# A change to a kernel

A Trainium2 kernel in raw Bass. Each change is traced through the code before it is run; then its result is given, and at the end why.

## The inputs

From the reference program:

~~~python
D_MODEL = 1024
BATCH = 1
SEQ = 512
DEPTH = 2
N_MIXERS = 2
PLE_DIM = 256
ATT_HEADS = 16
ATT_HEAD_DIM = 64
ATT_WIDTH = ATT_HEADS * ATT_HEAD_DIM
QUERY_BLOCK = 128
REC_HEADS = 8
REC_KEY_DIM = 128
REC_VAL_DIM = 128
REC_WIDTH = REC_HEADS * REC_KEY_DIM
REC_VWIDTH = REC_HEADS * REC_VAL_DIM
CHUNK = 64
N_ATT_LAYERS = (DEPTH + 1) // 2
N_REC_LAYERS = DEPTH // 2
EPS = 1e-6
DEPTH_2 = 1
GRID_W = 64
F32 = jnp.float32
HY_WIDTH = D_MODEL // 4
NA_HEAD_DIM = 64
NA_WIDTH = D_MODEL // 2
NA_HEADS = NA_WIDTH // NA_HEAD_DIM
POOL_WIDTH = D_MODEL // 4
POOL_WINDOWS = (2, 4, 8, 16)
POOL_GROUPS = len(POOL_WINDOWS)
POOL_GROUP_DIM = POOL_WIDTH // POOL_GROUPS
IN_WIDTH = 3 * HY_WIDTH + 3 * NA_WIDTH + POOL_WIDTH
SHORT_CONV = 3
FILTER_EMB = 33
FILTER_BANDS = (FILTER_EMB - 1) // 2
FILTER_HIDDEN = 64
DECAY_FAST = 0.3
DECAY_SLOW = 1.5
DECAY_TARGET = 1e-2
NA_KH_MAX = 8
NA_KW = 16
N_EXPERTS = 16
EC_CAPACITY = 2
EXPERT_FF = 2 * D_MODEL
_drawn_inputs = setup_inputs
def setup_inputs(seed=0):
    out = dict(first_inputs(seed))
    for name, value in second_inputs(seed + 1).items():
        if name != "x":
            out[name + "_2"] = value
    return out
def setup_inputs(seed=0):
    import zlib
    import numpy as np
    out = dict(_drawn_inputs(seed))
    spreads = {}
    factors = {'norm1_g_2': 3.758,
     'hy_short_b_2': 5.734,
     'hy_f_b1_2': 7.269,
     'hy_f_b2_2': 6.978,
     'hy_f_freq_2': 8.0,
     'na_rpb_2': 8.0,
     'mix_norm_g_2': 5.281,
     'norm2_g_2': 6.831,
     'final_g_2': 2.952}
    for name, (base, spread) in spreads.items():
        noise = np.random.default_rng([zlib.crc32(name.encode()), seed]).standard_normal(out[name].shape)
        drawn = base * np.exp(spread * noise) if base else spread * noise
        out[name] = __import__('jax').numpy.asarray(drawn.astype(out[name].dtype))
    for name, factor in factors.items():
        out[name] = (out[name] * factor).astype(out[name].dtype)
    return out
~~~

## The kernel

This version passes the check below. Parts that the changes do not touch are left out, as marked.

~~~python
from contextlib import ExitStack
import numpy as np
import concourse.bass as bass
from concourse import mybir
F32 = mybir.dt.float32
I32 = mybir.dt.int32
ALU = mybir.AluOpType
ACT = mybir.ActivationFunctionType
AX = mybir.AxisListType.X
P = 128
T = 512
TT = T // P
# ... lines 13 to 22 left out
CAP = 64
# ... lines 24 to 32 left out
def constants():
    ident = np.eye(P, dtype=np.float32)
# ... lines 35 to 47 left out
    table = np.concatenate([ident, causal, reset, window, slots, slot], axis=1)
# ... lines 49 to 89 left out
    def bank(self, name):
        return self.banks[self.index[name] % len(self.banks)]
    def nth(self, name):
        return self.index[name] + 1
    def drained(self, name):
        return self.drain_sem[self.reader[name]], self.rank[name]
# ... lines 96 to 121 left out
def psum_jobs():
# ... lines 123 to 231 left out
    def out2(i, half):
        for g in (0, 2, 1):
            yield ("out2", i, half, g), "dve"
# ... lines 235 to 266 left out
    yield from out2(0, 0)
    yield ("stat",), "act"
    yield from out2(0, 1)
    yield from out2(1, 0)
    yield from rows(("u", 3, 0), "dve", "act")
    yield from out2(1, 1)
    yield ("router", 0), "dve"
    yield from out2(2, 0)
    yield ("spread", 0), "act"
    yield from rows(("u", 3, 1), "dve", "act")
    yield from out2(2, 1)
    yield ("router", 1), "dve"
    yield ("out2", 3, 0, 0), "dve"
    yield from rows(("u", 3, 2), "dve", "act")
    for g in (2, 1):
        yield ("out2", 3, 0, g), "dve"
    yield ("spread", 1), "act"
    yield ("router", 2), "dve"
    for g in (0, 2):
        yield ("out2", 3, 1, g), "dve"
    yield ("spread", 2), "act"
    yield ("out2", 3, 1, 1), "dve"
# ... lines 289 to 335 left out
def two_blocks(nc, a, out):
    ctx = ExitStack()
    with ctx:
# ... lines 339 to 426 left out
        WIN = 80
        tab = sb("tab", P + T + T + WIN + CAP + 1)
        hT[NE - 2] = tab[:, P:P + 1024].rearrange("p (a b) -> p a b", a=16)
        ident, causal, reset = tab[:, 0:P], tab[:, P:P + T], tab[:, P + T:P + 2 * T]
        tile_T = tab[:, P:P + D].rearrange("p (k t) -> p k t", k=KT)
        window, slots = tab[:, P + 2 * T:P + 2 * T + WIN], tab[:, P + 2 * T + WIN:P + 2 * T + WIN + CAP]
        slot_of = tab[:, P + 2 * T + WIN + CAP:P + 2 * T + WIN + CAP + 1]
# ... lines 434 to 466 left out
        poolw = sb("poolw", 2 * P)
        fw = sb("fw", 64 + 64)
        banks = [ctx.enter_context(nc.psum_tensor(f"bank{n}", [P, T], F32)) for n in range(8)]
        filled, by_act, by_dve = sem("filled"), sem("drained_act"), sem("drained_dve")
        led = Ledger(list(psum_jobs()), banks, by_act, by_dve)
        nth, drained = led.nth, led.drained
# ... lines 473 to 481 left out
        def slab(name, src, kt, n, at, after, follows=None):
# ... lines 483 to 492 left out
        def half_slabs(tag, w, places, after, c0=0, follows=None):
# ... lines 494 to 541 left out
        slab(("count",), rows_of(a["inv_count"]), 2, T, 45584, ("u", 2, 3, 1))
# ... lines 543 to 545 left out
        slab(("out2", 0), w_cols(a["w_out_2"], 0, 512), KT, 512, 24576, ("cols", EARLY + 1, "d"))
        for n in range(2):
            slab(("inverse", n), rows_of(a["inverse"][n]), 2, T, 4096 + 1024 * n, ("cols", EARLY + 3, "d"))
        slab(("out2", 1), w_cols(a["w_out_2"], 512, 512), KT, 512, 20480, ("cols", EARLY + 3, "d"))
# ... lines 550 to 628 left out
        def _(sp):
# ... lines 630 to 676 left out
            for n in (0, 1, 2, 3, 7, 4, 5, 6, *range(WRING, len(EXPERT_SLABS))):
# ... lines 678 to 685 left out
                elif n == 4:
                    sp.wait_ge(filled, nth(("out2", 3, 0, 1)))
                elif n == 5:
                    sp.wait_ge(filled, nth(("out2", 3, 1, 1)))
# ... lines 690 to 723 left out
        def _(pool):
# ... lines 725 to 745 left out
            pool.dma_start(tab[:, P:], a["table"][:, P:]).then_inc(tab_loaded, 16)
# ... lines 747 to 749 left out
            pool.memset(poolw[:, :], 0.0).then_inc(poolw_zero, 1)
            pool.wait_ge(poolw_zero, 1)
            for g in range(4):
                r0 = 64 * (g % 2)
                pool.dma_start(poolw[r0:r0 + 64, P * (g // 2) + r0:P * (g // 2) + r0 + 64],
# ... lines 755 to 918 left out
        def _(pe):
# ... lines 920 to 923 left out
            def tile_transposes(tag, i, src):
                for half in range(2):
                    bank = job_bank((*tag, i, half))
                    for k in range(4):
                        c = P * (4 * half + k)
                        mm = pe.transpose(bank[:, P * k:P * k + P], src[:, c:c + P], ident)
# ... lines 930 to 1112 left out
            def head_transposes(h):
                pe.wait_ge(probs_scaled, h + 1)
                for j in range(TT):
                    bank = job_bank(("pt0", h, j))
                    for i in range(j, TT):
                        mm = pe.transpose(bank[:, P * (i - j):P * (i - j) + P],
                                          cut(prob0[h % 2] + tri[i] + P * j, P), ident)
# ... lines 1120 to 1177 left out
            def head_turned(h):
                pe.wait_ge(head_scaled, h + 1)
                bank = job_bank(("t1", h))
                for c in range(TT):
                    mm = pe.transpose(bank[:, P * c:P * c + P], onorm[:, c, :], ident)
# ... lines 1183 to 1186 left out
            for h in range(RH):
# ... lines 1188 to 1203 left out
                for c in range(TT - 1):
                    mm = pe.transpose(bank[:, P * c:P * c + P], kd1[:, P * c:P * c + P], ident)
# ... lines 1206 to 1269 left out
            def pair_transposes(m):
                for n in range(2):
# ... lines 1272 to 1275 left out
                    for at, s, c in ((0, 0, 64), (128, 1, 0), (256, 1, 128), (384, 2, 0)):
                        mm = pe.transpose(bank[:, at:at + P], strips[s][:, c:c + P], ident)
                    mm.then_inc(filled, 1)
                    bank = job_bank(("pt2", h, 1))
                    pe.transpose(bank[:, 0:P], strips[2][:, 128:256], ident)
                    pe.transpose(bank[:, P:2 * P], strips[3][:, 0:P], ident)
                    pe.transpose(bank[0:64, 2 * P:3 * P], strips[0][:, 0:64], ident)
                    pe.transpose(bank[0:64, 3 * P:4 * P], strips[3][:, 128:192], ident).then_inc(filled, 1)
# ... lines 1284 to 1311 left out
            pe.wait_ge(fsum, 1)
            for j in range(2):
                for part in range(2):
                    spectrum("H", j, part, lambda i, part: fh[:, i, 256 * part:256 * part + 256])
            pe.wait_ge(z_ready, 2)
            for i in range(TT):
                bank = job_bank(("zt", i))
                for m in range(2):
                    mm = pe.transpose(bank[:, P * m:P * m + P], hy[:, 2 + m, 256 * (i // 2) + i % 2:256 * (i // 2) + 256:2], ident)
                mm.then_inc(filled, 1)
            pe.wait_ge(*drained(("zt", 3)))
            for j in range(2):
                for part in range(2):
                    spectrum("Z", j, part, lambda i, part: zrow[:, i, :])
            pair_scores(0)
            for m in range(1, NH // 2 + 1):
                if m < NH // 2:
                    columns_early(EARLY + m)
                    columns_late(EARLY + m)
                else:
                    pe.wait_ge(pool_ready, 4)
                    pe.wait_ge(poolw_loaded, 64)
                    for n in range(2):
                        bank = job_bank(("pooled", n))
                        pe.matmul(bank[:, :], poolw[:, P * n:P * n + P], pdiff[:, n, :], start=True, stop=True).then_inc(filled, 1)
                    pe.wait_ge(prod_ready, 1)
                    for n in range(2):
                        bank = job_bank(("conv", n))
                        inverse = [need_slab(pe, ("inverse", part)) for part in range(2)]
                        for odd in range(2):
                            c = slice(256 * odd, 256 * odd + 256)
                            for part, src in ((0, zrow), (1, tmp2)):
                                for j in range(2):
                                    mm = pe.matmul(bank[:, c], src[:, 2 * odd + j, P * n:P * n + P], inverse[part][:, j, c],
                                                   start=(part == 0 and j == 0), stop=(part == 1 and j == 1))
                        mm.then_inc(filled, 1)
                pair_transposes(m - 1)
                if m < NH // 2:
                    pair_scores(m)
                pair_values2(m - 1)
            def out_group2(i, half, g, ks):
                w = need_slab(pe, ("out2", half))
                bank = job_bank(("out2", i, half, g))
                for k in ks:
                    mm = pe.matmul(bank[:, :], mixT2[:, k, P * i:P * i + P], w[:, k, :], start=(k == ks[0]), stop=(k == ks[-1]))
                mm.then_inc(filled, 1)
            out_groups = ((0, (0, 1)), (2, (6, 7)), (1, (2, 3, 4, 5)))
            def out_rows2(i, half):
                for g, ks in out_groups:
                    out_group2(i, half, g, ks)
            def rows_turned(i):
                pe.wait_ge(*drained(("out2", i, 1, 1)))
                tile_transposes(("u", 3), i, H[:, i, :])
            def router(i, ks):
                if ks[0] == 0:
                    tile_done(("u", 3), i)
                    if i == 0:
                        pe.wait_ge(router_scaled, 1)
                    if led.reused(("router", i)):
                        pe.wait_ge(*led.freed(("router", i)))
                bank = led.bank(("router", i))
                for k in ks:
                    mm = pe.matmul(bank[:, 0:NE], tile_T[:, k, :], w_small[:, k, :], start=(k == 0), stop=(k == KT - 1))
                if ks[-1] == KT - 1:
                    mm.then_inc(filled, 1)
            pe.wait_ge(mix_scaled, 2)
            pe.wait_ge(*drained(("pooled", 1)))
            pe.wait_ge(*drained(("o2", NH // 2 - 1)))
            out_rows2(0, 0)
            bank = job_bank(("stat",))
            pe.wait_ge(half_set, 3)
            pe.wait_ge(stat_added, 5)
            for i in range(TT):
                for g, (src, inv) in enumerate(((sq_hy, inv_256), (sq_na, inv_512), (sq_pool, inv_256))):
                    mm = pe.matmul(bank[:, 3 * i + g:3 * i + g + 1], src[:, 0, P * i:P * i + P], inv, start=True, stop=True)
            mm.then_inc(filled, 1)
            out_rows2(0, 1)
            def spread_affinities(i):
                bank = job_bank(("spread", i))
                pe.wait_ge(rt_out, i + 1)
# ... lines 1392 to 1397 stand in the diff
            router(0, range(KT))
            out_rows2(2, 0)
            spread_affinities(0)
            rows_turned(1)
            out_rows2(2, 1)
            router(1, range(KT))
            out_group2(3, 0, *out_groups[0])
            rows_turned(2)
            out_group2(3, 0, *out_groups[1])
            out_group2(3, 0, *out_groups[2])
            spread_affinities(1)
            router(2, range(KT))
            out_group2(3, 1, *out_groups[0])
# ... lines 1411 to 1423 stand in the diff
                extra = 1 + (n % WRING < 4 and n >= WRING)
                pe.wait_ge(w_loaded[n % WRING], 16 * (n // WRING + 1 + extra))
                return cut(wring[n % WRING], *shape)
            def moe_bank(name):
                if moe.reused(name):
                    pe.wait_ge(*moe.freed(name))
                return moe.bank(name)
            def gather_blocks(name, first, count):
                rows = H if name[1] < 2 else hn
                if name[1] == 2:
                    pe.wait_ge(rows_kept, 1)
                bank = moe_bank(name)
                for k in range(count):
                    kq, odd = divmod(first + k, 2)
                    for i in range(TT):
                        mm = pe.matmul(bank[:, P * k:P * k + P], rows[:, i, 256 * kq + odd:256 * kq + 256:2], ohp[:, i, :],
                                       start=(i == 0), stop=(i == TT - 1))
                mm.then_inc(moe_filled, 1)
            def gather_affinities(q):
                bank = moe_bank(("affs", q))
                for n in range(2):
                    e = 2 * q + n
                    for i in range(TT):
                        for part in range(2):
                            mm = pe.matmul(bank[64 * part:64 * part + 64, 2 * n:2 * n + 2], ohp[:, i, CAP * n:CAP * n + CAP],
                                           small[:, 96 + NE * i + e:177 + i:80 - (NE - 1) * i - e], start=(i == 0), stop=(i == TT - 1))
                mm.then_inc(moe_filled, 1)
            def gather(q):
                pe.wait_ge(picks_ready, q + 1)
                gather_blocks(("xs", q, 0), 0, 4)
                gather_blocks(("xs", q, 1), 4, 4)
                gather_affinities(q)
            def scatter(q, halves=(0, 1), tiles=range(TT)):
                pe.wait_ge(*moe.drained(("y", NE - 1, halves[0]) if q == PAIRS - 1 else ("y", 2 * q + 1)))
                pe.wait_ge(*moe.drained(("where", q)))
                for i in tiles:
                    for half in halves:
                        bank = moe_bank(("add", q, i, half))
                        pe.matmul(bank[:, :], ohT[:, P * i:P * i + P], yrow[:, 512 * half:512 * half + 512], start=True, stop=True
                                  ).then_inc(moe_filled, 1)
            def slots_turned():
                bank = moe_bank(("slot",))
                pe.wait_ge(loop_ready, 1)
                for i in range(TT):
                    mm = pe.transpose(bank[:, NE * i:NE * i + NE], posT[:, P * i:P * i + P], ident[0:NE, 0:NE])
                mm.then_inc(moe_filled, 1)
            def where_first():
                bank = moe_bank(("where", 0))
                for i in range(TT):
                    for n in range(2):
                        at = TT * n + i
                        mm = pe.matmul(bank[64 * n:64 * n + 64, P * i:P * i + P], place_of[:, at:at + 1].broadcast_to([P, 64]), ident,
                                       start=True, stop=True)
                mm.then_inc(moe_filled, 1)
            def where(q):
                bank = moe_bank(("where", q))
                for n in range(2):
                    e = 2 * q + n
                    mm = pe.matmul(bank[64 * n:64 * n + 64, :], ident[0:NE, e:e + 1].broadcast_to([NE, 64]), posT,
                                   start=True, stop=True)
                mm.then_inc(moe_filled, 1)
            def down(e):
                bank = moe_bank(("y", e))
                for b in range(4):
                    pe.wait_ge(*moe.drained(("hT", e, b)))
                    if (e, b) == (1, 3):
                        pe.wait_ge(down_loaded, 16)
                        wd = loose_down
                    else:
                        wd = expert_weights(SLAB_NUMBER["down", e, b], 4, D)
                    for j in range(4):
                        for half in range(2):
                            mm = pe.matmul(bank[64 * half:64 * half + 64, :], hT[e][:, 4 * b + j, :],
                                           wd[:, j, 512 * half:512 * half + 512],
                                           start=(b == 0 and j == 0), stop=(b == 3 and j == 3))
                    if b < 3:
                        mm.then_inc(w_read, 1)
                mm.then_inc(moe_filled, 1)
            pe.wait_ge(picks_ready, 1)
            gather_blocks(("xs", 0, 0), 0, 2)
# ... lines 1504 to 1531 left out
            for e in range(NE):
# ... lines 1533 to 1562 left out
                for b in range(4):
                    pe.wait_ge(h_ready2, 4 * e + b + 1)
                    bank = moe_bank(("hT", e, b))
                    for j in range(4):
                        mm = pe.transpose(bank[:, CAP * j:CAP * j + CAP], hrow[64:P, b, j::4], ident[64:P, 64:P])
# ... lines 1568 to 1589 left out
        def _(act):
# ... lines 1591 to 1664 left out
            act.dma_start(tab[:, 0:P], a["table"][:, 0:P]).then_inc(const_loaded, 16)
# ... lines 1666 to 1842 left out
            def row_squares(i):
                h_squares(i, drained(("out2", i, 1, 1)), row_junk)
# ... lines 1845 to 1908 left out
        def _(dve):
# ... lines 1910 to 2406 left out
            def head_scores(h):
# ... lines 2408 to 2412 left out
                for odd, same in enumerate((ident, ident[:, ::-1])):
# ... lines 2414 to 2546 left out
            dve.wait_ge(*slab_landed(("count",)))
# ... lines 2548 to 2672 left out
            def out_rows(i, half, groups=(0, 2, 1)):
                c = slice(512 * half, 512 * half + 512)
                for g in groups:
                    dve.wait_ge(filled, nth(("out2", i, half, g)))
                    ins = dve.scalar_tensor_tensor(H[:, i, c], led.bank(("out2", i, half, g))[:, :], rstd[:, 3 * i + g:3 * i + g + 1],
                                                   H[:, i, c], ALU.mult, ALU.add)
                    ins.then_inc(by_dve, 1)
                    dve.wait_ge(*drained(("out2", i, half, g)))
# ... lines 2681 to 2709 left out
            def count(e, i, part, others, op):
# ... lines 2711 to 2715 left out
            def count_earlier(i):
                for e in range(2):
                    count(e, i, 0, spread[:, e, 0:P * i], ALU.is_ge)
                dve.wait_ge(counted, count_total[0])
            def count_tile(i, e):
# ... lines 2721 to 2726 left out
                for earlier in range(i):
                    count(e, earlier, i, fresh, ALU.is_gt)
                count(e, i, 4, fresh, ALU.is_gt)
# ... lines 2730 to 2796 left out
            def gathered_blocks(name, first, count):
                dve.wait_ge(moe_filled, moe.nth(name))
                bank = moe.bank(name)
                dve.tensor_tensor(xs[name[1] % 2][:, first:first + count, :],
                                  bank[:, 0:P * count].rearrange("p (k s) -> p k s", k=count),
                                  gain_rows[:, first:first + count][:, :, None].broadcast_to([P, count, P]),
# ... lines 2803 to 2922 left out
~~~

## The check

Each version is built for the chip and then run in the instruction-level simulator with its race detector on. The run must end, and the outputs must be finite and agree with the reference within bounds. A version can fail by a data race, a semaphore race, a deadlock, NaN or inf, wrong values, a read of memory that it has not written, or a refusal by the build. The simulator fills memory that was never written with NaN and refuses most reads of bytes that still belong to an earlier tile.

## Change 1, to the kernel above

~~~diff
--- before.py
+++ after.py
@@ -1392,6 +1392,9 @@
                 for e in range(2):
                     mm = pe.transpose(bank[:, P * e:P * e + P], aff[:, NE * i + e:NE * i + e + 1].broadcast_to([P, P]), ident)
                 mm.then_inc(filled, 1)
+            def clock_held(count):
+                for n in range(count):
+                    pe.matmul(led.bank(("out2", 3, 1, 2))[:, 0:256], ident, poolw[:, 0:256], start=True, stop=True)
             out_rows2(1, 0)
             rows_turned(0)
             out_rows2(1, 1)
@@ -1411,13 +1414,18 @@
             out_group2(3, 1, *out_groups[1])
             spread_affinities(2)
             out_group2(3, 1, *out_groups[2])
+            pe.wait_ge(*drained(("out2", 3, 1, 2)))
+            clock_held(3)
             rows_turned(3)
+            clock_held(1)
             router(3, range(KT))
+            clock_held(3)
             spread_affinities(3)
             bank = job_bank(("aff",))
             for i in range(TT):
                 mm = pe.transpose(bank[0:NE, P * i:P * i + P], aff[:, NE * i:NE * i + NE], ident)
             mm.then_inc(filled, 1)
+            clock_held(8)
             pe.wait_ge(by_act, led.total["act"])
             pe.wait_ge(by_dve, led.total["dve"])
             def expert_weights(n, *shape):
~~~

### Trace

1. Hunks in order.
 - Hunk 1 defines `clock_held(count)`: `count` matmuls into `led.bank(("out2", 3, 1, 2))[:, 0:256]`, stationary `ident`, moving `poolw[:, 0:256]`, start and stop set, no increment.
 - Hunk 2 adds a PE wait on `drained(("out2", 3, 1, 2))`, then calls of 3, 1, 3 and 8 around `rows_turned(3)`, `router(3)`, `spread_affinities(3)` and the `aff` transposes. The last call precedes the by_act and by_dve total waits.

2. Operand legality. `ident` is `tab[:, 0:P]`, 128 by 128 F32. `poolw` is `sb("poolw", 2 * P)`, so `0:256` is its full width. The output is 128 partitions by 256 fp32, or 1024 bytes of a 2048-byte bank declared `[P, T]` F32. The `pooled` matmuls already use poolw with the F32 types, there as the stationary side. Both sides come from SBUF and the result goes to PSUM. Legal.

3. Which bank is this, and does a live job share it? `bank` returns `banks[index % 8]`. Let `out2 3 1 2` have index k. PE then takes, in order: `spread 2` at k+1, `out2 3 1 1` at k+2, two halves of `("u", 3, 3)` at k+3 and k+4 (`for half in range(2)`), `router 3` at k+5, `spread 3` at k+6, `aff` at k+7. The yields printed for the first two agree; the later yields are left out, but the seven PE uses are all printed. The next ledger job in bank k would be k+8, and PE issues none before the totals. So all fifteen dummy matmuls hit a bank with no later job of this ledger.

4. Does the previous tenant still get read? DVE's `out_rows` reads the bank with `scalar_tensor_tensor`, which carries `ins.then_inc(by_dve, 1)`. PE now waits on that rank before the first dummy. That orders the read of bank k ahead of the write, so neither a collision nor a lost partial product arises here.

5. Can the new wait hang? It sits after `out_group2(3, 1, *out_groups[2])`, so every group of tile 3 has been issued and its increment does not depend on later PE work. DVE drains groups in order 0, 2, 1. `rows_turned(3)` directly afterwards waits on `drained(("out2", 3, 1, 1))`, a later rank of the same DVE semaphore. The new wait is therefore implied by one the passing version already met. No cycle.

6. Do the dummies disturb an accumulation? The Trainium skill's page on PSUM says a start clears written bits over the one 2 KiB bank and the quadrants written. `router(3)` accumulates 8 k-steps in bank k+5, and `clock_held(1)` stands before it, `clock_held(3)` after its last k. Even in the middle, bank k would be apart. The transposes land in k+3, k+4, k+6 and k+7, where ACT or DVE may be reading; bank k differs from all of them.

7. Semaphore counts. The dummies have no `then_inc`, so `filled`, and with it every `nth`, is unchanged. by_act and by_dve totals are unchanged too.

8. Source bytes. `poolw` is zeroed by `pool.memset`, ordered by `poolw_zero`, then four 64 by 64 blocks are loaded. PE already waited `poolw_loaded, 64`, which is 4 × 16, the full count. Every column is written, so no NaN arrives by this route. `ident` comes from `act.dma_start(tab[:, 0:P], ...)` and has been read by PE since the start; `tile_T` and `hT[NE - 2]` begin at column P and miss it. Is `poolw` overwritten later, once `pooled` was finished? It is its own tensor, and no printed line writes it after the load; many lines are left out, so this is the one place not fully seen.

9. Handover to the expert phase. Eight dummies write bank k just before the totals, and `moe` may hand out bank k early without a wait, because `reused` is false for its first jobs. Could a dummy land on its data? The same skill page states that matmuls start and complete in program order, so the dummies land before any later PE write. A reader waits on `moe_filled`, attached to those later matmuls, and thus runs after the dummies too. The first expert matmul in an accumulation uses `start=(i == 0)`, which overwrites dummy values.

10. Weighing. The riskiest new access is the unsemaphored write to bank k; the added drained wait closes its front, and PE program order with `moe_filled` closes its back. The late read of `poolw` rests on the load wait and on no printed rewrite. Forecast: the version should pass, with results unchanged.

Verdict before the run: it passes the check (chance of passing: 90 in 100).

### Result

The version passed the check. It also gave the right result on a Trainium2 chip.

## Why change 1 passed

A near version failed with a data race:

~~~text
RaceCondition: Single-core race (core 0)
WRITE(tab) without proper synchronization with prior op READ(tab) which is PE instruction #2234, but this WRITE is only synchronized with PE instructions through #2229.
Prior Instruction I-4630 :  PE Matmult out=[dt.float32@bank5_set:[[512, 128], [1, 256]]] in=[dt.float32@tab_set:[[1297, 128], [1, 256]], dt.float32@tab_set:[[1297, 128], [1, 128]]] start_tensor_calc=True stop_tensor_calc=True tile_size=(128, 128) tile_position=(0, 0) 
Current Instruction I-11437 : DVE TensorCopy wait:S[filled]>=585 out=[dt.float32@tab_set+128:[[1297, 128], [1, 512]]] in=[dt.float32@bank0_set:[[512, 128], [1, 512]]]  update:S[drained_dve]++1
~~~

From that version to this one:

~~~diff
--- before.py
+++ after.py
@@ -1395,5 +1395,5 @@
             def clock_held(count):
                 for n in range(count):
-                    pe.matmul(led.bank(("out2", 3, 1, 2))[:, 0:256], ident, tab[:, 0:256], start=True, stop=True)
+                    pe.matmul(led.bank(("out2", 3, 1, 2))[:, 0:256], ident, poolw[:, 0:256], start=True, stop=True)
             out_rows2(1, 0)
             rows_turned(0)
~~~

The easiest thing to break was the operand of the dummy matmuls that run beside live evacuations. `clock_held(1)` sits between `rows_turned(3)` and `router(3)`, just when the turned tile is being copied to `tile_T = tab[:, P:P + D]`. The passing line reads `ident` and `poolw[:, 0:256]`. `ident` ends at column 128, and no printed line writes `poolw` after its load, which PE waited for with `pe.wait_ge(poolw_loaded, 64)`.

The near version read `tab[:, 0:256]`, whose upper 128 columns lie in `tile_T`. The message pairs that matmul, PE #2234 into bank5, with a DVE copy from bank0 to tab+128, 512 columns wide. Bank5 plus three jobs is bank0, the first half of `("u", 3, 3)`. DVE's wait covers PE only through #2229. The second half has four transposes, so #2234 is likely the single dummy after them, which the wait does not cover.

The rule comes from the message: a write by one engine must be synchronized with another engine's prior read of the same bytes.

The output side holds by `pe.wait_ge(*drained(("out2", 3, 1, 2)))` before the first dummy and by matmuls completing in program order, which the Trainium skill's PSUM page states.

The trace in hindsight. The forecast was right. Step 8 decided it: it separated `ident` from `tile_T` at column P and found no printed rewrite of `poolw`, which is exactly what the near version's message turns on. Step 3's placing of the jobs is borne out, since bank5 plus three gives the message's bank0. Steps 4 and 9 close the output bank at both ends, and the fifteen dummies recount as 3 + 1 + 3 + 8.

Step 8 rested partly on left-out lines for any later write of `poolw`, and step 9 on the unseen early jobs of `moe`; the clean run settles both for the simulator. The chip's right result is reported separately.

To carry over. When filler matmuls are added between real ones, check every column they read against buffers that another engine is rewriting at that point, as well as the PSUM bank they write.
